# A change to a kernel

A Trainium2 kernel in raw Bass. Each change is traced through the code before it is run; then its result is given, and at the end why.

## The inputs

From the reference program:

~~~python
D_MODEL = 1024
BATCH = 1
SEQ = 256
DEPTH = 2
N_HEADS = 16
QK_NOPE_DIM = 64
QK_ROPE_DIM = 32
QK_DIM = QK_NOPE_DIM + QK_ROPE_DIM
V_HEAD_DIM = 64
Q_LORA_RANK = 384
KV_LORA_RANK = 256
ROPE_THETA = 10000.0
Q_BLOCK = 128
HYENA_WIDTH = 1024
HYENA_ORDER = 2
SHORT_CONV_WIDTH = 3
FILTER_EMB_DIM = 33
FILTER_HIDDEN = 64
DECAY_TARGET = 1e-2
FAST_DECAY_PCT = 0.3
SLOW_DECAY_PCT = 1.5
N_EXPERTS = 16
EC_CAPACITY_FACTOR = 2
EXPERT_FF = 1408
N_BRANCHES = 2
RMS_EPS = 1e-6
COL_Q = 0
COL_KV = COL_Q + Q_LORA_RANK
COL_KROPE = COL_KV + KV_LORA_RANK
COL_HYENA = COL_KROPE + QK_ROPE_DIM
COL_GATE = COL_HYENA + (HYENA_ORDER + 1) * HYENA_WIDTH
IN_COLS = COL_GATE + N_BRANCHES * D_MODEL
kernel_name = "hybrid_mla_hyena_ec_moe_encoder"
~~~

The reference program's inputs, by name, type and shape:

~~~text
x: float32 [1, 256, 1024]
norm1_w: float32 [2, 1024]
w_in: float32 [2, 1024, 5792]
q_a_norm_w: float32 [2, 384]
w_q_b: float32 [2, 384, 1536]
kv_a_norm_w: float32 [2, 256]
w_kv_b: float32 [2, 256, 2048]
q_norm_w: float32 [2, 96]
k_norm_w: float32 [2, 96]
short_conv_w: float32 [2, 3, 3072]
short_conv_b: float32 [2, 3072]
filt_w1: float32 [2, 33, 64]
filt_b1: float32 [2, 64]
filt_freq1: float32 [2, 64]
filt_w2: float32 [2, 64, 64]
filt_b2: float32 [2, 64]
filt_freq2: float32 [2, 64]
filt_w3: float32 [2, 64, 2048]
filt_skip: float32 [2, 2, 1024]
w_attn_branch: float32 [2, 1024, 1024]
w_hyena_branch: float32 [2, 1024, 1024]
w_out: float32 [2, 1024, 1024]
norm2_w: float32 [2, 1024]
router_w: float32 [2, 1024, 16]
expert_w_gate: float32 [2, 16, 1024, 1408]
expert_w_up: float32 [2, 16, 1024, 1408]
expert_w_down: float32 [2, 16, 1408, 1024]
~~~

## The kernel

This version passes the check below. Parts that the changes do not touch are left out, as marked.

~~~python
from contextlib import ExitStack
import concourse.bass as bass
from concourse import mybir
F32 = mybir.dt.float32
ALU = mybir.AluOpType
ACT = mybir.ActivationFunctionType
AX = mybir.AxisListType
ds = bass.ds
P = 128
D, S, DEPTH = 1024, 256, 2
SB, DB = S // P, D // P
NH, NOPE, ROPE, VD = 16, 64, 32, 64
QK = NOPE + ROPE
# ... lines 14 to 17 left out
LAT = QR + ROPE + KVR
# ... lines 19 to 23 left out
CT = P // CAP
FB = 3
FT = FB * P
NF_TILES = FF // P
TILES = [[FB * j + b for j in range(CT) if FB * j + b < NF_TILES] for b in range(FB)]
# ... lines 29 to 31 left out
HW = 512
QC = 256
HELD = 2
HELD_AT = 5 * FF + 2 * FT
CONST_AT = 4 * FF
EPS = 1e-6
FREE = 1
# ... lines 39 to 41 left out
RING = len(SLOT_AT)
ROWS_HOMES = 3
# ... lines 44 to 49 left out
GBU = 2 * SLOT - A_COLS
SPARE = 3584
REGION = 12 * 1024 + SPARE + DB * S + 3072
SCR = NF_TILES * D + A_COLS - REGION
UNIT_HOMES = ((4, 0, 1, 2, 3, 4, 0, 1, 2, 3, 4, 0, 1, 2, 5, 6, 7),
# ... lines 55 to 57 left out
def unit_loads(L, n):
    home = UNIT_HOMES[L][n]
    return UNIT_HOMES[0].count(home) * L + UNIT_HOMES[L][0:n + 1].count(home)
# ... lines 61 to 93 left out
def build(nc, x, vecs, fvecs, qkw_in, consts_in, decay_in, w_lat, w_q_b, units_in,
          filt12, filt3, filt3_next, w_ga, w_gbu, w_down, w_down_last, out):
    with ExitStack() as ctx:
# ... lines 97 to 106 left out
        xnT_t = sb("xnT", DB * S)
        uT_t = region[:, REGION:REGION + 24 * S]
# ... lines 109 to 115 left out
        def bank(b, n=512, off=0, rows=P, row0=0):
            return ps_t[row0:row0 + rows, b, off:off + n]
        ident = cst[:, C_ID:C_ID + P]
        x3 = xt[:, :].rearrange("p (b d) -> p b d", b=SB)
        xnT = xnT_t[:, :].rearrange("p (i s) -> p i s", i=DB)
        xn2 = xnT_t[:, :].rearrange("p (b d) -> p b d", b=SB)
        uT = uT_t[:, :].rearrange("p (c s) -> p c s", s=S)
        aT = aT_t[:, :].rearrange("p (i s) -> p i s", s=S)
        xw = R[:, 0:DB * S].rearrange("p (i s) -> p i s", i=DB)
        q_t = R[:, 0:SB * NH * QK].rearrange("p (b c) -> p b c", b=SB)
        k0 = SB * NH * QK
        k_t = R[:, k0:2 * k0].rearrange("p (b c) -> p b c", b=SB)
        q_nope, k_nope = (a[:, :, 0:NH * NOPE].rearrange("p b (h c) -> p b h c", h=NH) for a in (q_t, k_t))
        q_rope, k_rope = (a[:, :, NH * NOPE:NH * QK].rearrange("p b (h c) -> p b h c", h=NH) for a in (q_t, k_t))
        v_t = R[:, 2 * k0:2 * k0 + SB * D].rearrange("p (b c) -> p b c", b=SB)
# ... lines 131 to 133 left out
        h1T = (R[0:64, 10688:10688 + S], xnT_t[0:64, 960:960 + S])
        rr = (R[0:64, 10944:10944 + 768], xnT_t[0:64, 192:960])
        habs = (R[:, 10688:11712], xnT_t[:, 1024:2048])
# ... lines 137 to 146 left out
        hflt = ([W[:, i * 1024:(i + 1) * 1024].rearrange("p (b c) -> p b c", b=SB) for i in range(2)],
                [spec[1][:, 1, 0:SB, HW:D], xnT_t[:, 0:1024].rearrange("p (b c) -> p b c", b=SB)])
        terms = W[0:NK, 0:2048].rearrange("p (k c) -> p k c", k=4)
        yf = region[0:NK, 12 * 1024:12 * 1024 + 2048].rearrange("p (k c) -> p k c", k=4)
        gm_t = W[:, 1024:2048].rearrange("p (t c) -> p t c", t=2)
        ksq = aT_t[:, :].rearrange("p (b h c) -> p b h c", b=SB, h=NH)
# ... lines 153 to 158 stand in the diff
        gselT = uT_t[:, SCR + 2304:SCR + 2560]
        sil = uT_t[:, SCR + 2560:SCR + 2560 + FT]
        hid_e = sil
        pick = uT_t[:, SCR + 2560 + FT:SCR + 2816 + FT].rearrange("p (b c) -> p b c", b=SB)
        hT = late[:, 0:FT]
# ... lines 164 to 187 left out
        krB = uT_t[:, 2600:2664].rearrange("p (b t c) -> p b t c", b=SB, t=2)
        qsq = uT_t[:, 3072:6144].rearrange("p (b c) -> p b c", b=SB)
# ... lines 190 to 199 left out
        def unit(L, n):
            home = UNIT_HOMES[L][n]
            if home >= RING:
                return R[:, (home - RING) * UNIT:(home - RING + 1) * UNIT]
            return ring[:, SLOT_AT[home]:SLOT_AT[home] + UNIT]
        def unit8(L, n):
            return unit(L, n).rearrange("p (i c) -> p i c", i=DB)
# ... lines 207 to 214 left out
        names = """one_dve half_dve consts_in dft_in vec_in fvec_in qkw_in filt_in decay_in wqb_in filt3_in wgbu_in wga_third_in wga_last_in wu_tail_in out_done
        norm1_rms r_dve r2_dve xT_psum xw_dve xw_act r_psum xnT_dve lat_psum lat_rms lat_ready latT_psum latT_dve latT_act
        filt_psum arg_dve sin_act q_psum q_act kv_psum kv_dve ksq_act qkss_dve qkrms_act qw_pool kw_pool rqk_dve kr_pool qkw_scaled qk_ready
        proj_psum conv_act conv_dve
        qkT_psum qkT_act score_psum max_dve exp_act p_dve pT_psum pT_dve pv_psum oT_act
# ... lines 220 to 226 stand in the diff
        s = {n: sem(n) for n in names}
        x_in = [sem(f"x_in{t}") for t in range(SB)]
        wlat_in = [sem(f"wlat_in{k}") for k in range(2)]
        wd_in = [sem(f"wd_in{b}") for b in range(5)]
        wga_in = [sem(f"wga_in{i}") for i in range(2)]
        unit_in = [sem(f"unit_in{i}") for i in range(RING + ROWS_HOMES)]
        block = ctx.enter_context(nc.Block())
        @block.sync
        def _(sp):
            for L in range(DEPTH):
                def unit_is_used(n):
                    if n == 0:
                        sp.wait_ge(s["kv_psum"], (L + 1) * 8)
                    elif n < 7:
                        sp.wait_ge(s["proj_psum"], L * 24 + 4 * n)
                    elif n < 11:
                        sp.wait_ge(s["gate_psum"], L * 8 + (4 if n < 9 else 8))
# ... lines 244 to 250 stand in the diff
                else:
                    sp.wait_ge(s["h_dve"], (L + 1) * 4)
                sp.wait_ge(s["up_done"], L * E + FREE)
                for k in range(2):
                    cols = slice(DB * LAT // 2 * k, DB * LAT // 2 * (k + 1))
                    sp.dma_start(ring[:, M1AT + cols.start:M1AT + cols.stop], w_lat[L, :, cols]).then_inc(wlat_in[k], 16)
                def load_unit(n):
                    sp.dma_start(unit(L, n), units_in[L, n]).then_inc(unit_in[UNIT_HOMES[L][n]], 16)
# ... lines 259 to 267 left out
                sp.wait_ge(s["xs_dve"], L * NG * 4 + FREE)
                sp.dma_start(fvec[:, :], fvecs[L]).then_inc(s["fvec_in"], 16)
                if L > 0:
                    sp.wait_ge(s["o_psum"], L * E + FREE)
# ... lines 272 to 275 left out
                def load_gate_b_up(e):
                    cols = slice(0, HELD_AT if e == 1 else GBU)
                    if e == 1 and L == DEPTH - 1:
                        rest = slice(CONST_AT + C_TRI - C_F, HELD_AT)
                        cols = slice(0, CONST_AT)
                        sp.dma_start(wgbu[:, rest], w_gbu[L * E + e, :, rest]).then_inc(s["wu_const_in"], 16)
                    sp.dma_start(wgbu[:, cols], w_gbu[L * E + e, :, cols]).then_inc(s["wgbu_in"], 16)
                def load_gate_a_first(cols):
                    sp.dma_start(wg_a[0][:, cols], w_ga[L * E, :, cols]).then_inc(wga_in[0], 16)
                def load_gate_a_second(c0, c1):
                    cols = slice(c0 - NF_TILES * D, c1 - NF_TILES * D)
                    sp.dma_start(region[:, c0:c1], w_ga[L * E + 1, :, cols]).then_inc(wga_in[1], 16)
                def load_gate_a_third(cols, arrived):
                    sp.dma_start(wg_a[0][:, cols], w_ga[L * E + 2, :, cols]).then_inc(arrived, 16)
                def load_gate_a_last(cols, arrived):
                    sp.dma_start(wg_a[1][:, cols], w_ga[L * E + E - 1, :, cols]).then_inc(arrived, 16)
                def load_gate_b_up_last(e):
                    for cols, arrived in ((slice(0, (UP_TAIL - 1) * FF), "wgbu_in"), (slice((UP_TAIL - 1) * FF, GBU), "wu_tail_in")):
                        sp.dma_start(wgbu[:, cols], w_gbu[L * E + e, :, cols]).then_inc(s[arrived], 16)
                def load_down(e):
                    sp.dma_start(R[:, 0:NF_TILES * D], w_down[L * E + e]).then_inc(wd_in[0], 16)
                def load_down_block(e, b, arrived):
                    cols = slice(CT * D * b, CT * D * b + len(TILES[b]) * D)
                    sp.dma_start(R[:, cols], w_down[L * E + e, :, cols]).then_inc(arrived, 16)
                for n in UNIT_ORDER[L]:
                    home = UNIT_HOMES[L][n]
                    before = [m for m in range(n) if UNIT_HOMES[L][m] == home]
# ... lines 303 to 321 left out
                sp.wait_ge(s["merged_dve"], L * 8 + 3)
                load_gate_b_up(0)
                sp.wait_ge(s["merged_dve"], L * 8 + 6)
# ... lines 325 to 327 left out
                for b in range(FB):
                    unit_is_used(14 + b)
                    load_down_block(0, b, wd_in[0])
                    if b == 0:
                        sp.wait_ge(s["merged_dve"], (L + 1) * 8)
# ... lines 333 to 335 left out
                sp.wait_ge(s["lgT_psum"], (L + 1) * SB)
# ... lines 337 to 340 left out
                sp.wait_ge(s["xn2_act"], (L + 1) * SB)
# ... lines 342 to 344 left out
                for e in range(1, E):
                    if e == 1:
# ... lines 347 to 350 left out
                        load_gate_a_third(slice(6 * FF, A_COLS), wga_in[0])
# ... lines 352 to 354 left out
                    elif last_layer and e == E - 1:
                        load_gate_a_last(slice(2 * FF, A_COLS), wga_in[1])
                    sp.wait_ge(s["up_done"], L * E + e + FREE)
                    (load_gate_b_up if e < E - 1 else load_gate_b_up_last)(e)
                    if last_layer and e == E - 2:
                        sp.wait_ge(s["gate_a"], L * E + e)
                        load_gate_a_last(slice(0, 2 * FF), s["wga_last_in"])
                    sp.wait_ge(s["o_psum"], L * E + e + FREE)
# ... lines 363 to 367 left out
                    else:
                        for b, (c0, c1) in enumerate(((0, NF_TILES), (NF_TILES, 2 * NF_TILES), (2 * NF_TILES, 3 * NF_TILES),
                                                      (3 * NF_TILES, 4 * NF_TILES - 3), (4 * NF_TILES - 3, 4 * NF_TILES))):
                            cols = slice(c0 * QC, c1 * QC)
                            sp.dma_start(R[:, cols], w_down_last[L, :, cols]).then_inc(wd_in[b], 16)
            for k, cols in enumerate((slice(0, 2 * QC), slice(2 * QC, 3 * QC), slice(3 * QC, D))):
                sp.wait_ge(s["x_dve"], DEPTH * E * 4 + X_FREE - 2 + k)
                sp.dma_start(out[0, :, cols].rearrange("(b p) d -> p b d", p=P), x3[:, :, cols]).then_inc(s["out_done"], 16)
            sp.wait_ge(s["out_done"], 48)
        @block.gpsimd
        def _(pool):
            def sum_of_halves(L):
                for it in range(4):
                    pool.wait_ge(s["habs_act"], L * 4 + it + 1)
                    nc.gpsimd.tensor_tensor(habs[L][:, 0:HW], habs[L][:, 0:HW], habs[L][:, HW:2 * HW],
                                            ALU.add).then_inc(s["habs_pool"], 1)
            for L in range(DEPTH):
# ... lines 385 to 396 left out
                pool.drain()
                pool.wait_ge(s["rqk_dve"], L + 1)
                nc.gpsimd.tensor_tensor(
                    k_nope[:, 1], k_nope[:, 1],
                    rqk[:, 3 * NH:4 * NH].unsqueeze(2).to_broadcast([P, NH, NOPE]),
# ... lines 402 to 407 stand in the diff
        def _(pe):
            mm = nc.tensor.matmul
            tp = nc.tensor.transpose
            def unit_arrived(L, n):
                pe.wait_ge(unit_in[UNIT_HOMES[L][n]], 16 * unit_loads(L, n))
            for n in ("gate_done", "up_done", "o_psum"):
                pe.sem_inc(s[n], FREE)
            def unread(count):
                for _ in range(count):
                    mm(bank(7, S), late[:, 0:P], late[:, 0:S], start=True, stop=True)
            def filter_hidden(L, k):
                if k == 0:
                    pe.wait_ge(s["dft_in"], 16)
                    pe.wait_ge(s["filt_in"], 16 * (L + 1))
                    mm(bank(7, S), w12[L][0:33, 0:P], cst[0:33, C_FEAT:C_FEAT + S],
                       start=True, stop=True).then_inc(s["filt_psum"], 1)
                else:
                    pe.wait_ge(s["consts_in"], 16)
                    pe.wait_ge(s["sin_act"], 2 * L + 1)
                    mm(bank(7, S), w12[L][:, 64:64 + P], h1T[L], start=True, stop=True).then_inc(s["filt_psum"], 1)
            def filter_time(L, it):
# ... lines 429 to 434 left out
                for t in range(SB):
                    if L == 0:
                        k = slice(64 * t, 64 * (t + 1))
                        h, w = h2T[L][k], w3[L][k, n * D + c * HW:n * D + (c + 1) * HW]
                    else:
                        k = slice(64 * n, 64 * (n + 1))
                        h, w = h2T[L][k, t * P:(t + 1) * P], w3[L][k, c * HW:(c + 1) * HW]
                    m = mm(bank(t), h, w, start=True, stop=True)
# ... lines 443 to 446 left out
            def filter_spectrum(L, it, f, bank0):
# ... lines 448 to 450 left out
                for par in range(2):
                    m = mm(bank(bank0 + par, rows=NK), basis(par, f), hflt[L][it % 2][:, par], start=True, stop=True)
                m.then_inc(s["dft_psum"], 1)
            def filter_sum(L, it, b, off):
# ... lines 455 to 457 left out
                for j in range(4):
                    m = mm(bank(b, 1, off + j), habs[L][:, j * P:(j + 1) * P], ones, start=True, stop=True)
# ... lines 460 to 484 left out
            for L in range(DEPTH):
# ... lines 486 to 573 left out
                def next_gates():
# ... lines 575 to 578 left out
                    if i >= 2 and g == 0:
                        pe.wait_ge(s["sig_act"], L * 8 + i)
                    gate_product(i, g, bank(7 if i else 2, S, g * S))
                def gate_product(i, g, dst):
# ... lines 583 to 585 left out
                    if g == 1:
                        m.then_inc(s["gate_psum"], 1)
# ... lines 588 to 655 left out
                def z_transposed(it):
# ... lines 657 to 661 left out
                    if it >= 2:
                        pe.wait_ge(s["b_dve"], L * 8 + 2 * it)
                        pe.wait_ge(s["post_dve"], L * 4 + it - 1 + FREE)
# ... lines 665 to 668 left out
                def to_spectrum(it):
                    n, c = it // 2, it % 2
                    pe.wait_ge(s["z_act"], L * 4 + max(it + 1, 2))
                    if it == 0:
                        pe.wait_ge(s["sig_act"], L * 8 + 1)
# ... lines 674 to 680 left out
                def from_spectrum(it):
                    pe.wait_ge(s["yf_dve"], L * 4 + it + 1)
                    if it >= 1:
                        pe.wait_ge(s["post_dve"], L * 4 + it - 1 + FREE + 1)
# ... lines 685 to 692 left out
                def branch(i, g):
# ... lines 694 to 699 left out
                    elif i < 2:
                        pe.wait_ge(s["post_dve"], (L + 1) * 4 + FREE)
                    elif g == 0:
                        pe.wait_ge(s["merged_dve"], L * 8 + i - 1)
                    for k in range(DB):
                        m = mm(bank(2 * (i % 2) + 1, S, g * S), unit8(L, n)[:, k, j * P:(j + 1) * P],
                               (uT if g else aT)[:, k], start=k == 0, stop=k == DB - 1)
                    if g == 1:
                        m.then_inc(s["branch_psum"], 1)
                def own_filter(it):
# ... lines 710 to 713 left out
                    if it == 0:
                        pe.wait_ge(s["sig_act"], 1)
# ... lines 716 to 753 left out
                from_spectrum(3)
                branch(1, 0)
                branch(0, 1)
                branch(1, 1)
# ... lines 758 to 806 stand in the diff
                def held(k):
                    t, c = k // 2, k % 2
                    return mm(bank(4 + k), ident, x3[:, t, c * HW:(c + 1) * HW], start=True, stop=False)
                held(0)
                pe.wait_ge(s["aff_dve"], (L + 1) * SB)
                for t in range(SB):
                    m = tp(bank(0, P, t * P, rows=E), aff[:, t], ident)
# ... lines 814 to 825 left out
                mm(bank(0, SB * E, S), tri, picked, start=True, stop=False)
                mm(bank(0, E, S + E), ones.to_broadcast([P, P]), picked[:, 0:E], start=False,
                   stop=True).then_inc(s["rank_psum"], 1)
                def group(g, last):
                    pe.wait_ge(s["pick_dve"], L * NG + g + 1)
                    pe.wait_ge(s["xn2_act"], (L + 1) * SB)
                    pe.wait_ge(s["o_act"], L * E + g * GROUP + FREE)
                    pe.wait_ge(s["o_dve"], L * E + g * GROUP + FREE)
                    def picked_rows(b):
                        if b >= 2:
                            pe.wait_ge(s["xs_dve"], 4 * (L * NG + g) + b - 1 + FREE)
                        for i in (2 * b, 2 * b + 1):
                            for t in range(SB):
                                m = mm(bank(b % 2, P, (i % 2) * P), xn2[:, t, i * P:(i + 1) * P], pick[:, t],
# ... lines 840 to 846 left out
                    for q in range(GROUP):
                        e = g * GROUP + q
                        n = L * E + e
                        def product(b, w, i):
                            for j in range(CT):
                                row, c0 = w[i], j * FT
                                if b == 3 and e == 1 and i >= DB - 2 and (i == DB - 1 or j >= 2):
                                    row, c0 = xt, (i - 1) * FF - HELD_AT + j * FT
                                elif b == 3 and e == 1 and i == DB - 3 and j < 3 and L == DEPTH - 1:
                                    row, c0 = cst, C_F + j * FT
                                m = mm(bank(b, QW[j], rows=CAP, row0=CAP * j), xs[:, i, q * CAP:(q + 1) * CAP],
                                       row[:, c0:c0 + QW[j]], start=i == 0, stop=i == DB - 1)
                            return m
# ... lines 860 to 871 left out
                        pe.wait_ge(s["sil_act"], n + FREE)
                        for i in range(DB):
# ... lines 874 to 876 left out
                            if q == 0 and i % 2 == 0:
                                pe.wait_ge(s["xs_dve"], 4 * (L * NG + g) + i // 2 + 1 + FREE)
# ... lines 879 to 884 left out
                        pe.wait_ge(s["hid_dve"], n + FREE)
                        product(3, wu[home], 0).then_inc(s["gate_a"], 1)
# ... lines 887 to 904 left out
                        pe.wait_ge(s["hid_dve"], n + 1 + FREE)
# ... lines 906 to 914 left out
                        pe.wait_ge(s["o_act"], n + FREE)
                        pe.wait_ge(s["o_dve"], n + FREE)
# ... lines 917 to 931 left out
                        for k in range(4):
                            t, c = k // 2, k % 2
                            if k == 0:
                                pe.wait_ge(s["o_act"], n + 1 + FREE)
                            if k == 1:
                                pe.wait_ge(s["o_dve"], n + 1 + FREE)
# ... lines 938 to 948 left out
                def last_output(n):
# ... lines 950 to 987 left out
                    pe.wait_ge(s["o_dve"], n + 1 + FREE)
                    quarter_to_tokens(2)
                    pe.wait_ge(s["o_act"], n + 1 + FREE)
# ... lines 991 to 996 left out
        def _(act):
# ... lines 998 to 1009 left out
            for n in ("sil_act", "o_act"):
                act.sem_inc(s[n], FREE)
            for L in range(DEPTH):
# ... lines 1013 to 1032 left out
                act.drain()
# ... lines 1034 to 1071 left out
                act.drain()
# ... lines 1073 to 1108 left out
                def head_pair(g):
                    act.wait_ge(s["pv_psum"], L * (NH // 2) + g + 1)
                    af(aT[:, g], bank(7, S), ACT.Copy).then_inc(s["oT_act"], 1)
# ... lines 1112 to 1132 left out
                def sigmoids(i, dst, b):
                    act.wait_ge(s["gate_psum"], L * 8 + i + 1)
                    af(dst, bank(b), ACT.Sigmoid).then_inc(s["sig_act"], 1)
# ... lines 1136 to 1141 left out
                def odd_z(it):
                    if it >= 1:
                        act.wait_ge(s["prod_dve"], L * 4 + it)
                    for f in range(2):
                        act.wait_ge(s["zf_psum"], L * 8 + 2 * it + f + 1)
                        af(ab[:, 2 + f], bank(2 * f + 1, rows=NK), ACT.Copy).then_inc(s["odd_act"], 1)
# ... lines 1148 to 1162 left out
                odd_z(2)
                sigmoids(4, sg[4], 7)
                z_out(3)
                sigmoids(5, sg[5], 7)
                odd_z(3)
# ... lines 1168 to 1174 stand in the diff
                def mean_of_first(t):
                    af(n2[:, 2 + t:3 + t], n2[:, t:t + 1], ACT.Identity, bias=eps, scale=1.0 / D)
                    act.drain()
                def root(t):
# ... lines 1179 to 1185 stand in the diff
                    m.then_inc(s["xn2T_act"], 1)
                def normed(t):
                    act.wait_ge(s["n2_dve"], L * SB + t + 1)
                    af(xn2[:, t], x3[:, t], ACT.Copy, scale=n2[:, t:t + 1]).then_inc(s["xn2_act"], 1)
                load_sqrt_table()
                squares(0, 0)
                act.wait_ge(s["fvec_in"], 16 * (L + 1))
# ... lines 1193 to 1200 stand in the diff
                scaled_copies(1, 1)
                squares(1, 1)
                root(1)
                scaled_copies(1, 3)
                for t in range(SB):
                    act.wait_ge(s["lmax_dve"], L * SB + t + 1)
                    af(aff[:, t], bank(5 + t, E, t * E), ACT.Exp, bias=lmax[:, t:t + 1],
                       scale=n2[:, t:t + 1], accum_out=lmax[:, 2 + t:3 + t]).then_inc(s["lexp_act"], 1)
# ... lines 1209 to 1217 left out
                def expert(e, last, ahead=(), held=False):
                    n = L * E + e
                    act.wait_ge(s["gate_done"], n + 1 + FREE)
                    act.wait_ge(s["hid_dve"], n + FREE)
                    af(sil[:, 0:2 * P], bank(2, 2 * P), ACT.Silu)
                    af(sil[0:ROWS_LAST, 2 * P:FT], bank(2, P, 2 * P, rows=ROWS_LAST),
# ... lines 1224 to 1234 left out
                    if last:
# ... lines 1236 to 1239 left out
                        act.wait_ge(s["o_psum"], n + 1 + FREE)
                        af(o_sb[:, 3 * QC:D], bank(4, QC), ACT.Copy).then_inc(s["o_act"], 1)
                    else:
                        act.wait_ge(s["o_psum"], n + 1 + FREE)
# ... lines 1244 to 1250 left out
                else:
                    act.wait_ge(s["post_dve"], (L + 1) * 4 + FREE)
# ... lines 1253 to 1261 left out
        def _(dve):
            tt, ts, stt = nc.vector.tensor_tensor, nc.vector.tensor_scalar, nc.vector.scalar_tensor_tensor
            recip, copy, reduce = nc.vector.reciprocal, nc.vector.tensor_copy, nc.vector.tensor_reduce
            def conv(L, b):
# ... lines 1266 to 1270 left out
                dve.drain()
                stt(uT[:, ch, 0:S - 1], bank(pb, S - 1, 1), vec[:, V_CW + 48 + ch:V_CW + 49 + ch],
                    uT[:, ch, 0:S - 1], ALU.mult, ALU.add).then_inc(s["conv_dve"], 1)
            def sine_argument(L, k):
# ... lines 1275 to 1278 left out
                dve.drain()
                ts(turns, a, 1.0 / TWO_PI, ROUND, ALU.mult, ALU.add)
                dve.drain()
                ts(turns, turns, ROUND, None, ALU.subtract)
                dve.drain()
                src = a
                for part in TWO_PI_PARTS:
                    stt(rest, turns, -part, src, ALU.mult, ALU.add)
                    dve.drain()
# ... lines 1288 to 1300 left out
            def filter_parts(L, it, banks, sums):
                n, c = it // 2, it % 2
                cs = slice(c * HW, (c + 1) * HW)
                for f in range(2):
# ... lines 1305 to 1307 left out
                    tt(odd, even, odd, ALU.subtract).then_inc(s["spec_dve"], 1)
# ... lines 1309 to 1311 left out
                dve.drain()
                recip(hinv[:, k:k + 4], hsum[:, k:k + 4])
                tt(hskip[:, k:k + 4], hsum[:, k:k + 4], vec[:, V_SKIP + k:V_SKIP + k + 4], ALU.mult)
                dve.drain()
# ... lines 1316 to 1325 left out
            def rope(T, A, B, cos, sin, swap=None):
# ... lines 1327 to 1329 left out
                dve.drain()
# ... lines 1331 to 1334 left out
            for n in ("post_dve", "xs_dve", "hid_dve", "o_dve"):
                dve.sem_inc(s[n], FREE)
            dve.sem_inc(s["x_dve"], X_FREE)
            for L in range(DEPTH):
# ... lines 1339 to 1345 left out
                dve.drain()
# ... lines 1347 to 1355 left out
                dve.drain()
                lr_kt = lr[:, 0:4].rearrange("p (k t) -> p k t", t=SB)
                tt(lr_kt, lr_kt, n1[:, 0:2].unsqueeze(1).to_broadcast([P, 2, SB]), ALU.mult)
                dve.drain()
# ... lines 1360 to 1376 left out
                dve.drain()
                tt(qkw[:, QK:QK + NOPE], qkw[:, QK:QK + NOPE], qkw[:, 0:NOPE], ALU.mult).then_inc(s["qkw_scaled"], 1)
# ... lines 1379 to 1384 left out
                dve.drain()
                reduce(kss, krA2, AX.X, ALU.add)
                dve.drain()
# ... lines 1388 to 1413 left out
                dve.drain()
# ... lines 1415 to 1419 left out
                def rotated_q(t):
# ... lines 1421 to 1424 left out
                    dve.drain()
# ... lines 1426 to 1428 left out
                dve.drain()
# ... lines 1430 to 1442 left out
                def largest_scores(G, pair):
                    for hd in (2 * pair, 2 * pair + 1):
                        reduce(smax[:, hd], bank(3 + hd).rearrange("p (t k) -> p t k", t=SB), AX.X, ALU.max, negate=True)
                    dve.drain()
# ... lines 1447 to 1449 left out
                def probabilities(G, hd):
# ... lines 1451 to 1453 left out
                    dve.drain()
# ... lines 1455 to 1485 left out
                def sums(it):
                    dve.drain()
                    for f in range(2):
# ... lines 1489 to 1491 left out
                        tt(odd, even, odd, ALU.subtract).then_inc(s["b_dve"], 1)
                def products(it):
# ... lines 1494 to 1497 left out
                    dve.drain()
                    tt(terms[:, :], ab[:, :], filt, ALU.mult)
                    dve.drain()
                    for f in range(2):
                        tt(ab_f[f], ab_f[f], filt_f[1 - f], ALU.mult)
                    dve.drain()
                    tt(terms_f[0], terms_f[0], terms_f[1], ALU.subtract)
                    dve.drain()
                    tt(terms_f[1], ab_f[0], ab_f[1], ALU.add).then_inc(s["prod_dve"], 1)
                def spectrum(it):
                    dve.drain()
                    if it >= 1:
                        dve.wait_ge(s["y_psum"], L * 8 + 2 * it)
                    for par, op in enumerate((ALU.add, ALU.subtract)):
                        m = tt(yf[:, 2 * par:2 * par + 2], terms[:, 0:2], terms[:, 2:4], op)
                    m.then_inc(s["yf_dve"], 1)
                def gate_z(it):
                    n, c = it // 2, it % 2
                    for jj in range(2):
                        dve.wait_ge(s["y_psum"], L * 8 + 2 * it + jj + 1)
                        b0 = 4 * c + 2 * jj
                        for r in range(2):
                            k = n * DB + b0 + r
                            in_time = uT[:, b0 + r].rearrange("p (m two) -> p m two", two=2)
                            stt(in_time, in_time, hskip[:, k:k + 1],
                                bank(5 + jj, S, r * S).rearrange("p (two m) -> p m two", two=2), ALU.mult, ALU.add)
                        dve.drain()
# ... lines 1525 to 1528 left out
                    m.then_inc(s["post_dve"], 1)
                sums(0)
                products(0)
# ... lines 1532 to 1534 left out
                products(1)
# ... lines 1536 to 1538 left out
                products(2)
                spectrum(2)
                sums(3)
                products(3)
                gate_z(2)
                spectrum(3)
                gate_z(3)
                for i in range(DB):
                    dve.wait_ge(s["sig_act"], L * 8 + i + 1)
                    dve.wait_ge(s["branch_psum"], L * 8 + i + 1)
                    gm = gm_t[:, i % 2]
# ... lines 1550 to 1562 stand in the diff
                    m.then_inc(s["xn2T_dve"], 1)
                def logits_by_k(t):
                    dve.wait_ge(s["lgT_psum"], L * SB + t + 1)
                    copy(lgT[:, t * P:(t + 1) * P], bank(4, P, t * P)).then_inc(s["lgT_dve"], 1)
                def inverse_norm(t):
                    dve.wait_ge(s["norm2_rms"], L * SB + t + 1)
                    recip(n2[:, t:t + 1], n2[:, 2 + t:3 + t]).then_inc(s["n2_dve"], 1)
                def largest(t):
                    dve.wait_ge(s["lg_psum"], L * SB + t + 1)
                    reduce(lmax[:, t:t + 1], bank(5 + t, E, t * E), AX.X, ALU.max, negate=True)
                    dve.drain()
                    tt(lmax[:, t:t + 1], lmax[:, t:t + 1], n2[:, t:t + 1], ALU.mult).then_inc(s["lmax_dve"], 1)
                def affinities(t):
                    dve.wait_ge(s["lexp_act"], L * SB + t + 1)
# ... lines 1577 to 1593 stand in the diff
                largest(1)
                affinities(0)
                affinities(1)
                dve.wait_ge(s["affT_psum"], L + 1)
                left = bank(0, S, rows=E)
                for _ in range(CAP // 8):
                    nc.vector.max(top8, left)
                    dve.drain()
                    m = nc.vector.match_replace(work, top8, left, -1.0)
                    dve.drain()
                    left = work
# ... lines 1605 to 1608 left out
                dve.drain()
                tt(pos_flat, picked, bank(0, SB * E, S), ALU.mult)
                dve.drain()
                def group(g, last, first=False):
                    for t in range(SB):
                        m = tt(pick[:, t].rearrange("p (q c) -> p q c", q=GROUP),
# ... lines 1615 to 1618 left out
                    for b in range(4):
                        dve.wait_ge(s["xs_psum"], 4 * (L * NG + g) + b + 1)
                        tt(xs[:, 2 * b:2 * b + 2], bank(b % 2, S).rearrange("p (i c) -> p i c", i=2),
                               fvec[:, W_N2 + 2 * b:W_N2 + 2 * b + 2].unsqueeze(2).to_broadcast([P, 2, P]),
                               ALU.mult).then_inc(s["xs_dve"], 1)
                    for q in range(GROUP):
# ... lines 1625 to 1632 left out
                        dve.wait_ge(s["sil_act"], n + 1 + FREE)
                        dve.wait_ge(s["up_done"], n + 1 + FREE)
                        tt(hid_e[:, 0:2 * P], sil[:, 0:2 * P], bank(3, 2 * P), ALU.mult)
                        tt(hid_e[0:ROWS_LAST, 2 * P:FT], sil[0:ROWS_LAST, 2 * P:FT],
                           bank(3, P, 2 * P, rows=ROWS_LAST), ALU.mult).then_inc(s["hid_dve"], 1)
# ... lines 1638 to 1645 left out
                        dve.wait_ge(s["o_psum"], n + 1 + FREE)
                        copy(o_sb[:, 512:1024], bank(1)).then_inc(s["o_dve"], 1)
                        for k in range(4):
# ... lines 1649 to 1652 left out
                            xc = x3[:, t, c * 512:(c + 1) * 512]
                            if held:
                                copy(xc, bank(4 + k)).then_inc(s["x_dve"], HELD)
                            else:
                                tt(xc, xc, bank(6 + k % 2), ALU.add).then_inc(s["x_dve"], 1)
                def last_output(n):
                    def added(c):
                        dve.wait_ge(s["y2_psum"], n * 4 + c + 1)
                        xc = x3[:, :, c * QC:(c + 1) * QC]
                        tt(xc, xc, bank(6 + c % 2).rearrange("p (t c) -> p t c", t=SB), ALU.add).then_inc(s["x_dve"], 1)
# ... lines 1663 to 1710 left out
def kernel(**inputs):
# ... lines 1712 to 1715 left out
    def cols(v):
# ... lines 1717 to 1739 left out
    def half(w, c0):
# ... lines 1741 to 1774 left out
~~~

## The check

Each version is built for the chip and then run in the instruction-level simulator with its race detector on. The run must end, and the outputs must be finite and agree with the reference within bounds. A version can fail by a data race, a semaphore race, a deadlock, NaN or inf, wrong values, a read of memory that it has not written, or a refusal by the build. The simulator fills memory that was never written with NaN and refuses most reads of bytes that still belong to an earlier tile. The race detector takes semaphore waits and drains, with what follows from them, as order. Queue order serves between TensorE's matmuls and transposes, except in the row-tile case below; on another engine it does not order a compute instruction's write after an earlier compute instruction's read, whatever the distance. It also counts as data races, when nothing orders them, two engines on one PSUM bank and 32-partition quadrant, reads included; two matmuls from different row tiles of one tiling mode into one bank and quadrant; and two Pool instructions in which different Q7 cores both read or both write the same 16 partitions, the cores being counted from each operand's start partition. A wait on an engine's compute instruction covers its earlier compute instructions. Most reads of SBUF or PSUM bytes last written under another tensor's name are refused, padding included.

## Change 1, to the kernel above

~~~diff
--- before.py
+++ after.py
@@ -153,6 +153,7 @@
         rpA = uT_t[:, 3072:3584].rearrange("p (h t c) -> p h t c", h=NH, t=2)
         rpB = uT_t[:, 3584:4096].rearrange("p (h t c) -> p h t c", h=NH, t=2)
         mT = uT_t[:, 2048:4096].rearrange("p (i s) -> p i s", s=S)
+        wsum = (xnT_t[:, 0:4 * HW], uT_t[:, 4096:4096 + 4 * HW])
         xs = uT_t[:, SCR:SCR + 1024].rearrange("p (i c) -> p i c", i=DB)
         o_sb = uT_t[:, SCR + 1024:SCR + 2048]
         gsel = uT_t[:, SCR + 2048:SCR + 2304].rearrange("p (b c) -> p b c", b=SB)
@@ -220,7 +221,7 @@
         f3_psum h_dve habs_act habs_pool dft_psum hsum_psum hodd_act spec_dve
         zT_psum z_act zf_psum odd_act b_dve prod_dve yf_dve y_psum post_dve
         gate_psum branch_psum sig_act merged_dve
-        wout_psum xmid_dve n2_dve norm2_rms xn2_act xn2T_psum xn2T_dve xn2T_act lgT_psum lgT_dve lg_psum lmax_dve lexp_act
+        tok_sum_dve w_sum_pool wout_psum xmid_dve n2_dve norm2_rms xn2_act xn2T_psum xn2T_dve xn2T_act lgT_psum lgT_dve lg_psum lmax_dve lexp_act
         aff_dve affT_psum left_dve leftT_psum picked_dve rank_psum x_held_psum wu_x_in wu_const_in
         pick_dve xs_psum xs_dve gsel_dve gselT_psum gselT_act gate_rows gate_a gate_done up_done sil_act hid_dve hT_psum hT_dve
         o_quarter_psum o_psum o_act o_first_act o_dve o_second_dve y2_psum x_dve""".split()
@@ -244,7 +245,7 @@
                     elif n < 15:
                         sp.wait_ge(s["branch_psum"], L * 8 + (4 if n < 13 else 8))
                     else:
-                        sp.wait_ge(s["wout_psum"], L * 4 + (3 if n == 15 else 4))
+                        sp.wait_ge(s["wout_psum"], L * 7 + (6 if n == 15 else 7))
                 if L == 0:
                     for t in range(SB):
                         sp.dma_start(x3[:, t], x[0, t * P:(t + 1) * P]).then_inc(x_in[t], 16)
@@ -402,6 +403,23 @@
                     ALU.mult).then_inc(s["kr_pool"], 1)
                 if L == 0:
                     sum_of_halves(0)
+                left, right = unit(L, 15), unit(L, 16)
+                k_first, k_second = slice(0, 4 * HW), slice(4 * HW, 8 * HW)
+                for n in (15, 16):
+                    pool.wait_ge(unit_in[UNIT_HOMES[L][n]], 16 * unit_loads(L, n))
+                pool.wait_ge(s["gate_psum"], (L + 1) * 8)
+                nc.gpsimd.tensor_tensor(wsum[0], left[:, k_first], right[:, k_first],
+                                        ALU.subtract).then_inc(s["w_sum_pool"], 1)
+                pool.wait_ge(s["post_dve"], (L + 1) * 4 + FREE)
+                pool.drain()
+                nc.gpsimd.tensor_tensor(wsum[1], left[:, k_second], wsum[0],
+                                        ALU.subtract).then_inc(s["w_sum_pool"], 1)
+                nc.gpsimd.tensor_tensor(left[:, k_first], left[:, k_second], left[:, k_first],
+                                        ALU.subtract).then_inc(s["w_sum_pool"], 1)
+                pool.drain()
+                pool.wait_ge(s["wout_psum"], L * 7 + 2)
+                nc.gpsimd.tensor_tensor(right[:, k_second], right[:, k_second], wsum[1],
+                                        ALU.subtract).then_inc(s["w_sum_pool"], 1)
                 if L < DEPTH - 1:
                     sum_of_halves(L + 1)
         @block.tensor
@@ -758,49 +776,74 @@
                 for i in range(2, DB):
                     branch(i, 0)
                     branch(i, 1)
-                def w_out(t, c, k0, k1):
-                    if t == 0 and k0 == 0:
-                        unit_arrived(L, 15 + c)
+                def product(b, rows, cols, k0=0, k1=4):
                     for k in range(k0, k1):
-                        if t == 0 and c == 0 and k == DB - 1:
-                            pe.wait_ge(s["merged_dve"], (L + 1) * 8)
-                        m = mm(bank(4 + 2 * t + c), mT[:, k, t * P:(t + 1) * P], unit8(L, 15 + c)[:, k],
-                               start=k == 0, stop=k == DB - 1)
-                    if k1 == DB:
+                        m = mm(bank(b), rows[:, k], cols[:, k * HW:(k + 1) * HW],
+                               start=k == 0, stop=k == 3)
+                    if k1 == 4:
                         m.then_inc(s["wout_psum"], 1)
+                def rows_of(a, half, t):
+                    return a[:, 4 * half:4 * half + 4, t * P:(t + 1) * P]
+                def w_rows(n, half):
+                    return unit(L, n)[:, 4 * HW * half:4 * HW * (half + 1)]
+                def w_sum_ready(k):
+                    pe.wait_ge(s["w_sum_pool"], L * 4 + k)
+                def tok_sum_ready(k):
+                    pe.wait_ge(s["tok_sum_dve"], L * 4 + k)
+                def added(k):
+                    pe.wait_ge(s["xmid_dve"], L * 14 + k)
                 def x_transposed(t, c):
-                    pe.wait_ge(s["xmid_dve"], L * 4 + 2 * t + c + 1)
+                    added(((11, 5), (12, 14))[t][c])
                     for b in (2 * c, 2 * c + 1):
                         for i in (2 * b, 2 * b + 1):
                             m = tp(bank(b, P, i % 2 * S + t * P), x3[:, t, i * P:(i + 1) * P], ident)
                         m.then_inc(s["xn2T_psum"], 1)
                 def logits_by_k(t):
-                    for i in range(DB):
-                        if i % 4 == 0:
-                            pe.wait_ge(s["xn2T_dve"], 4 * L + 2 * t + 1 + i // 4)
-                            pe.wait_ge(s["xn2T_act"], 4 * L + 2 * t + 1 + i // 4)
+                    for n in range(DB):
+                        i = (n + 4 * (1 - t)) % DB
+                        if n % 4 == 0:
+                            pe.wait_ge(s["xn2T_dve"], 4 * L + 2 * t + 1 + n // 4)
+                            pe.wait_ge(s["xn2T_act"], 4 * L + 2 * t + 1 + n // 4)
                         m = mm(bank(4, P, t * P, rows=EP, row0=EP * (i % 4)),
                                fvec[:, W_RT + i * EP:W_RT + (i + 1) * EP], aT[:, i, t * P:(t + 1) * P],
-                               start=i < 4, stop=i >= 4)
+                               start=n < 4, stop=n >= 4)
                     m.then_inc(s["lgT_psum"], 1)
                 def logits(t):
                     pe.wait_ge(s["lgT_dve"], 2 * L + t + 1)
                     mm(bank(5 + t, E, t * E), lgT[:, t * P:(t + 1) * P], cst[:, C_SUM:C_SUM + E],
                        start=True, stop=True).then_inc(s["lg_psum"], 1)
-                pe.wait_ge(s["merged_dve"], L * 8 + 7)
+                unit_arrived(L, 16)
+                unit_arrived(L, 15)
+                pe.wait_ge(s["sig_act"], (L + 1) * 8)
+                pe.wait_ge(s["merged_dve"], L * 8 + 4)
+                product(7, rows_of(mT, 0, 0), w_rows(16, 0))
+                pe.wait_ge(s["merged_dve"], (L + 1) * 8)
+                product(5, rows_of(mT, 1, 0), w_rows(16, 1))
+                tok_sum_ready(1)
+                w_sum_ready(1)
+                product(6, rows_of(aT, 0, 0), wsum[0])
+                tok_sum_ready(2)
+                w_sum_ready(2)
+                product(4, rows_of(aT, 1, 0), wsum[1])
+                tok_sum_ready(3)
+                added(4)
+                product(7, rows_of(aT, 1, 1), w_rows(15, 1))
                 pe.wait_ge(s["consts_in"], 16)
-                w_out(0, 0, 0, DB)
-                w_out(0, 1, 0, DB)
-                w_out(1, 0, 0, DB)
+                x_transposed(0, 1)
+                tok_sum_ready(4)
+                w_sum_ready(3)
+                added(5)
+                product(5, rows_of(aT, 0, 1), w_rows(15, 0))
                 x_transposed(0, 0)
-                x_transposed(0, 1)
-                w_out(1, 1, 0, 3)
+                w_sum_ready(4)
+                added(7)
+                product(6, rows_of(mT, 1, 1), w_rows(16, 1), 0, 2)
                 pe.wait_ge(s["fvec_in"], 16 * (L + 1))
                 logits_by_k(0)
                 x_transposed(1, 0)
-                w_out(1, 1, 3, 6)
+                product(6, rows_of(mT, 1, 1), w_rows(16, 1), 2, 3)
                 logits(0)
-                w_out(1, 1, 6, DB)
+                product(6, rows_of(mT, 1, 1), w_rows(16, 1), 3, 4)
                 x_transposed(1, 1)
                 logits_by_k(1)
                 logits(1)
@@ -1168,7 +1211,7 @@
                 for i in range(6, DB):
                     sigmoids(i, sg[i], 7)
                 def squares(t, c):
-                    act.wait_ge(s["xmid_dve"], L * 4 + 2 * t + c + 1)
+                    act.wait_ge(s["xmid_dve"], L * 14 + ((11, 11), (12, 14))[t][c])
                     af(xnT_t[:, D + c * HW:D + (c + 1) * HW], x3[:, t, c * HW:(c + 1) * HW], ACT.Square,
                        accum_out=(n2, n2b)[c][:, t:t + 1])
                     act.drain()
@@ -1179,7 +1222,7 @@
                     af(n2[:, 2 + t:3 + t], n2b[:, t:t + 1], ACT.Sqrt, bias=n2[:, 2 + t:3 + t],
                        scale=1.0 / D).then_inc(s["norm2_rms"], 1)
                 def scaled_copies(t, b):
-                    act.wait_ge(s["xn2T_psum"], L * 8 + 4 * t + b + 1)
+                    act.wait_ge(s["xn2T_psum"], L * 8 + 4 * t + (b + 2 * (1 - t)) % 4 + 1)
                     for i in (2 * b, 2 * b + 1):
                         m = af(aT[:, i, t * P:(t + 1) * P], bank(b, P, (i % 2) * S + t * P), ACT.Copy,
                                scale=fvec[:, W_N2 + i:W_N2 + i + 1])
@@ -1193,8 +1236,8 @@
                 mean_of_first(0)
                 squares(0, 1)
                 root(0)
+                scaled_copies(0, 3)
                 scaled_copies(0, 1)
-                scaled_copies(0, 3)
                 normed(0)
                 squares(1, 0)
                 mean_of_first(1)
@@ -1550,13 +1593,16 @@
                     tt(gm, sg[i], bank(2 * (i % 2) + 1), ALU.mult)
                     dve.drain()
                     tt(mT[:, i], gm[:, 0:S], gm[:, S:2 * S], ALU.add).then_inc(s["merged_dve"], 1)
-                def x_mid(k):
-                    t, c = k // 2, k % 2
-                    dve.wait_ge(s["wout_psum"], L * 4 + k + 1)
+                def rows_of(a, half, t):
+                    return a[:, 4 * half:4 * half + 4, t * P:(t + 1) * P]
+                def token_sum(out, a, b, op):
+                    tt(out, a, b, op).then_inc(s["tok_sum_dve"], 1)
+                def x_add(t, c, b, products):
+                    dve.wait_ge(s["wout_psum"], L * 7 + products)
                     xc = x3[:, t, c * 512:(c + 1) * 512]
-                    tt(xc, xc, bank(4 + k), ALU.add).then_inc(s["xmid_dve"], 1)
+                    tt(xc, xc, bank(b), ALU.add).then_inc(s["xmid_dve"], 1)
                 def scaled_copies(t, b):
-                    dve.wait_ge(s["xn2T_psum"], L * 8 + 4 * t + b + 1)
+                    dve.wait_ge(s["xn2T_psum"], L * 8 + 4 * t + (b + 2 * (1 - t)) % 4 + 1)
                     for i in (2 * b, 2 * b + 1):
                         m = ts(aT[:, i, t * P:(t + 1) * P], bank(b, P, (i % 2) * S + t * P),
                                fvec[:, W_N2 + i:W_N2 + i + 1], None, ALU.mult)
@@ -1577,17 +1623,31 @@
                     recip(lmax[:, 2 + t:3 + t], lmax[:, 2 + t:3 + t])
                     dve.drain()
                     ts(aff[:, t], aff[:, t], lmax[:, 2 + t:3 + t], None, ALU.mult).then_inc(s["aff_dve"], 1)
+                dve.drain()
+                token_sum(rows_of(aT, 0, 0), rows_of(mT, 0, 1), rows_of(mT, 1, 1), ALU.add)
+                dve.drain()
+                token_sum(rows_of(aT, 1, 0), rows_of(aT, 0, 0), rows_of(mT, 0, 0), ALU.subtract)
+                for t, c in ((0, 1), (0, 0), (1, 0), (1, 1)):
+                    x_add(t, c, 7, 1)
+                dve.drain()
+                token_sum(rows_of(aT, 1, 1), rows_of(mT, 1, 0), rows_of(aT, 1, 0), ALU.subtract)
+                token_sum(rows_of(aT, 0, 1), rows_of(mT, 0, 0), rows_of(mT, 0, 1), ALU.subtract)
+                x_add(0, 1, 5, 2)
+                x_add(0, 0, 6, 3)
+                x_add(1, 0, 6, 3)
+                for t, c in ((0, 0), (1, 0), (1, 1)):
+                    x_add(t, c, 4, 4)
+                x_add(0, 0, 7, 5)
                 dve.wait_ge(s["fvec_in"], 16 * (L + 1))
-                x_mid(0)
-                x_mid(1)
-                x_mid(2)
+                scaled_copies(0, 2)
+                x_add(1, 0, 5, 6)
                 scaled_copies(0, 0)
-                scaled_copies(0, 2)
+                x_add(1, 1, 5, 6)
                 inverse_norm(0)
                 logits_by_k(0)
                 scaled_copies(1, 0)
                 largest(0)
-                x_mid(3)
+                x_add(1, 1, 6, 7)
                 scaled_copies(1, 2)
                 inverse_norm(1)
                 logits_by_k(1)
~~~

### Trace

1. Hunks in order.
 - `wsum`: two [P, 2048] buffers, all of `xnT_t` and `uT_t[:, 4096:6144]`.
 - Names: `tok_sum_dve`, `w_sum_pool` added.
 - `unit_is_used`: `wout_psum` thresholds 3/4 of 4 become 6/7 of 7.
 - Pool: four `tensor_tensor` subtractions on units 15 and 16.
 - PE: eight-step `w_out` replaced by seven four-step products on banks 4 to 7, with reordered transposes and logits.
 - ACT: `squares`, `scaled_copies` thresholds; copies 3 and 1 swapped.
 - DVE: four token sums into `aT`, fourteen `x_add`, scaled copies reordered.

2. Is the algebra right? Write A11, A12, A21, A22 for `mT` (t, half), B11, B21 for unit 15's halves, B12, B22 for unit 16's. Token sums: S1=A21+A22, S2=S1-A11, S4=A12-S2, S3=A11-A21. Weight sums: T1=B11-B12, T2=B21-T1, T3=B21-B11, and B22-T2. Products: P1=A11·B12, P2=A12·B22, P3=S1·T1, P4=S2·T2, P5=S4·B21, P6=S3·T3, P7=A22·(B22-T2).
 This is Winograd's form with the columns exchanged: (0,1)=P1+P2; (0,0)=P1+P3+P4+P5; (1,0)=P1+P3+P4+P6; (1,1)=P1+P4+P6+P7. The `x_add` calls give exactly those sums, so the values agree.

3. `xmid_dve` counts: P1 gives 1 to 4; P2 (0,1) gives 5; P3 gives 6, 7; P4 gives 8, 9, 10; P5 (0,0) gives 11; P6 gives 12, 13; P7 gives 14. `((11, 5), (12, 14))` names the last add of each quarter. The total of 14 matches `L * 14`.

4. Transposes: for t=0 the order is (0,1), then (0,0), so banks 2, 3, 0, 1 count 1 to 4; `(b + 2 * (1 - t)) % 4 + 1` gives 3, 4, 1, 2 for b=0..3. For t=1 it gives 1 to 4 in order. `logits_by_k(0)` takes i=4..7 first, after DVE copy 2 and ACT copy 3, then 0..3 after copies 0 and 1. These match.

5. Does Pool order its operands? Op 1 waits for both units and for `gate_psum` 8(L+1), PE's last printed read of `xnT`. `pool.drain()` closes T1 before op 2 reads it, and op 1's read of left-first before op 3 overwrites it. PE never reads raw B11. Op 4 waits for `wout_psum` L*7+2, so P2 has read B22, and a drain closes `wsum[1]`. All operands are SBUF, as GpSimd requires. Ops 2 and 3 share only a read of left-second on one start partition, so each core reads its own partitions.
 The next layer's `habs[1]` and the second buffer of `hflt[1]` lie in `xnT_t`; the lines that schedule that filter are partly left out, and nothing printed puts it between the gates and `squares`.

6. PSUM reuse. Bank 7 is written after `sig_act` (L+1)*8. P5 reuses it after `added(4)`, P6 reuses bank 5 after `added(5)`, P7 reuses bank 6 after `added(7)`. Bank 4 goes to `logits_by_k(0)` after `added(11)`, past P4's adds. Banks 5 and 6 go to `logits` after `lgT_dve`, which follows adds 13 and 14 on DVE. P7 is split, but no other start touches bank 6 meanwhile. PE covers every reader.

7. `aT` reuse. The first token sum follows DVE's wait for `branch_psum` 8, so `branch(7, 0)` has read it. S2 is read by token sum 3 and overwritten by `scaled_copies(0, 2)`: P5 waits for `tok_sum_ready(3)`, and DVE waits for `wout_psum` 5 first, so that write after read is closed. ACT's copies follow `xmid_dve` 11, which carries the same order. `squares` over `wsum[0]` waits for 11, hence P4, hence op 2.

8. Can it hang? PE needs 4 (after P1), 5 (after P2), 7 (after P3), 11 (after P5), 12 (after P6), 14 (after P7); DVE reaches each with products PE has already issued. `scaled_copies(0, 2)` needs transpose count 1, issued before P6. P7's last step precedes `x_transposed(1, 1)`. No printed cycle. SP's thresholds 6 and 7 follow the last readers of units 15 and 16.

9. Now the fourteen adds as DVE neighbours: each runs `tt(xc, xc, bank(b), ALU.add)`, reading and writing the same slice of `x3`. Is each pair on one slice ordered? After P1's adds a `dve.drain()` stands before token sum 3, so adds 5, 6 and 7 are closed against adds 1 to 4.

10. Next come `x_add(0, 0, 6, 3)` (6), `x_add(1, 0, 6, 3)` (7), then `x_add(0, 0, 4, 4)` (8) and `x_add(1, 0, 4, 4)` (9). No drain stands there. Add 8 rereads and rewrites `x3[:, 0, 0:512]`, which add 6 read and wrote. Its only wait is `wout_psum` L*7+4. P4 is behind `tok_sum_ready(2)` and `w_sum_ready(2)`; no PE wait before P4 asks for `xmid_dve` 6. The wait can be met already, P4 having finished before add 6 starts. So no semaphore carries add 6 to add 8, nor 7 to 9.

11. Add 11, `x_add(0, 0, 7, 5)`, has the same gap against add 8: P5 waits only for `added(4)` and `tok_sum_ready(3)`. Add 12 against 9: P6 waits only for `tok_sum_ready(4)`, `w_sum_ready(3)` and `added(5)`, and the transpose count `scaled_copies(0, 2)` needs is behind 5. Add 13 against 10 is closed, since `scaled_copies(0, 0)` waits for a transpose behind `added(11)`.

12. Does distance close it? One other add stands between 6 and 8. The Trainium skill's VectorE page says its drain is a start gap and does not make a same-engine read-after-write safe; it adds that one intervening DVE instruction removed the staleness measured. That could serve the reread. The stated race rule, though, refuses queue order for a write after an earlier read at any distance outside TensorE: add 6 reads `xc`, and add 8 writes it. The opening would be a detector that takes the read as finished with add 6's own write.

13. Weighing. Algebra, counts, PSUM reuse and Pool order hold. The remaining fault is DVE's repeated in-place updates of `x3` with neither drain nor carrying wait, first at add 8 after add 6 in layer 0, on every schedule. The forecast is a data race; the doubt is whether the intervening instruction counts as order.

Verdict before the run: it fails with a data race (chance of passing: 33 in 100).

### Result

The version failed with a data race.

~~~text
RaceCondition: Single-core race (core 0)
READ(x) without proper synchronization with prior op WRITE(x) which is DVE instruction #352, but this READ is only synchronized with DVE instructions through #348.
Prior Instruction I-8141 : DVE TensorTensor wait:S[wout_psum]>=3 out=[dt.float32@x_set:[[2048, 128], [1, 512]]] in=[dt.float32@x_set:[[2048, 128], [1, 512]], dt.float32@ps_set+3072:[[4096, 128], [1, 512]]] op=AluOpType.add  update:S[xmid_dve]++1
Current Instruction I-8145 : DVE TensorTensor wait:S[wout_psum]>=4 out=[dt.float32@x_set:[[2048, 128], [1, 512]]] in=[dt.float32@x_set:[[2048, 128], [1, 512]], dt.float32@ps_set+2048:[[4096, 128], [1, 512]]] op=AluOpType.add  update:S[xmid_dve]++1
~~~

## Trying a fix

Step 10 found this. Instruction #352, I-8141, is add 6 (bank 6, `wout_psum` 3); I-8145 is add 8 (bank 4, count 4), ordered only through #348, add 4. Step 11's pairs, 8 to 11 and 9 to 12, need the same closing.

~~~diff
--- before.py
+++ after.py
@@ -1636,6 +1636,8 @@
                 x_add(0, 0, 6, 3)
                 x_add(1, 0, 6, 3)
+                dve.drain()
                 for t, c in ((0, 0), (1, 0), (1, 1)):
                     x_add(t, c, 4, 4)
+                dve.drain()
                 x_add(0, 0, 7, 5)
                 dve.wait_ge(s["fvec_in"], 16 * (L + 1))
~~~

The first drain orders adds 6 and 7 before 8 and 9; the second orders 8, 9 and 10 before 11, 12 and 13. The drain in `largest(0)` already separates 13 from 14. No count or byte changes, and a drain waits only for earlier DVE work, so no new cycle arises. The doubt is a second fault in left-out lines, likeliest the next layer's filter over `xnT_t` beside `wsum[0]`. Chance of passing: 77 in 100.

The patched version passed the check.

The pass bears out the pairing and shows that no second fault was hidden; it was not run on a chip. The patch cures the fault with real order and gives up only the overlap of adds on either side of each drain. "ordered only through #348, add 4": #348 is add 4 only if a drain takes no number, otherwise the drain after it. The forecast's worry over `wsum[0]` guessed at left-out lines and did not come true. Neither drain was tested alone.

## Why change 1 failed

The check decides this: waits and drains, with what follows from them, are order, while DVE queue order is not, here for a read after an earlier write. Before the change `x_mid` added to each slice once, so no such pair existed among these adds. Harm on a chip is unclear: the Trainium skill's VectorE page says that the engine's own drain between instructions does not make a read-after-write safe, yet one intervening instruction removed the staleness it measured, and here one intervenes.

The trace in hindsight. Step 10 decided it, naming the exact pair and showing that the wait for P4 carries no order.

Step 12 offered the write after an earlier read as the refusal and left the reread as possibly served. The message names a READ of `x` after a WRITE. The doubt of step 13, whether an intervening instruction counts as order, is settled for the checker: it does not. For the chip it stays open.

The further pairs of step 11, 8 to 11 and 9 to 12, recount correctly, though no message names them. The patched version closes both with the drain before `x_add(0, 0, 7, 5)`. Step 5 rested partly on left-out lines; the pass shows no fault there.

To carry over. When one addition to a slice becomes several in-place additions on VectorE, check each consecutive pair on the same slice for a drain, or a wait that really follows the earlier add; a wait on the matmul that feeds the later add does not supply it unless that matmul is itself ordered after the earlier add, by its own wait or by one that it follows.
